# A change to a kernel

A Trainium2 kernel in raw Bass. Each change is traced through the code before it is run; then its result is given, and at the end why.

## The inputs

From the reference program:

~~~python
D_MODEL = 1024
BATCH = 1
SEQ = 512
DEPTH = 1
CTX_LEN = 256
GRID_W = 64
F_GROUPS = 4
F_GROUP_DIM = 128
F_DIM = F_GROUPS * F_GROUP_DIM
NQK_HEADS = 4
NV_HEADS = 8
DK = 128
DV = 128
QK_DIM = NQK_HEADS * DK
V_DIM = NV_HEADS * DV
QKV_DIM = 2 * QK_DIM + V_DIM
CONV_K = 3
CHUNK = 64
BETA_OFF = QKV_DIM
A_OFF = BETA_OFF + 2 * NV_HEADS
GDN_IN_COLS = A_OFF + 2 * NV_HEADS
Z_OFF = GDN_IN_COLS
F_OFF = Z_OFF + V_DIM
GA_OFF = F_OFF + F_DIM
GB_OFF = GA_OFF + D_MODEL
IN_COLS = GB_OFF + D_MODEL
N_EXPERTS = 32
TOP_K = 4
D_EXPERT = D_MODEL
SWIGLU_ALPHA = 1.702
SWIGLU_LIMIT = 7.0
MOE_BLOCK = 128
EPS = 1e-6
DEPTH_2 = 2
HEAD_DIM = 64
NA_HEADS = 4
SW_HEADS = 6
SW_KV_HEADS = 2
AX_HEADS = 6
AX_KV_HEADS = 2
MIX_WIDTH = (NA_HEADS + SW_HEADS + AX_HEADS) * HEAD_DIM
NA_WIN_ROWS = 8
NA_WIN_COLS = 16
SW_RADIUS = 128
BLOCK = 128
T5_BUCKETS = 32
T5_MAX_DIST = 128
ROPE_THETA = 10000.0
FFN_HIDDEN = ((8 * D_MODEL + 3 * 256 - 1) // (3 * 256)) * 256
IN_WIDTH = sum(IN_SPLITS)
def setup_inputs(seed=0):
    out = dict(first_inputs(seed))
    for name, value in second_inputs(seed + 1).items():
        if name != "x":
            out[name + "_2"] = value
    return out
def setup_inputs(seed=0):
    import zlib
    import numpy as np
    out = dict(_drawn_inputs(seed))
    spreads = {}
    factors = {'ctx': 8.0,
     'c_ctx': 8.0,
     'norm1_g': 3.558,
     'gdn_norm_g': 5.773,
     'b_router': 5.091,
     'b_gate': 8.0,
     'b_up': 8.0,
     'b_down': 8.0,
     'g_attn_2': 8.0,
     'rpb_na_2': 7.161,
     'sink_sw_2': 8.0,
     't5_table_2': 8.0,
     'gq_ax_2': 8.0,
     'gk_ax_2': 8.0,
     'g_group_2': 8.0,
     'g_ffn_2': 8.0,
     'g_final_2': 5.451}
    for name, (base, spread) in spreads.items():
        noise = np.random.default_rng([zlib.crc32(name.encode()), seed]).standard_normal(out[name].shape)
        drawn = base * np.exp(spread * noise) if base else spread * noise
        out[name] = __import__('jax').numpy.asarray(drawn.astype(out[name].dtype))
    for name, factor in factors.items():
        out[name] = (out[name] * factor).astype(out[name].dtype)
    return out
~~~

## The kernel

This version passes the check below. Parts that the changes do not touch are left out, as marked.

~~~python
from contextlib import ExitStack
import numpy as np
import concourse.bass as bass
from concourse import mybir
F32 = mybir.dt.float32
F32R = mybir.dt.float32r
I32 = mybir.dt.int32
U32 = mybir.dt.uint32
ACT = mybir.ActivationFunctionType
ALU = mybir.AluOpType
AX = mybir.AxisListType
P = 128
D = 1024
KD = D // P
SEQ = 512
NT = SEQ // P
CTX = 256
NC = CTX // P
# ... lines 19 to 22 left out
NQK, NV, DH = 4, 8, 128
QKV = (2 * NQK + NV) * DH
# ... lines 25 to 30 left out
NE, TOPK = 32, 4
# ... lines 32 to 41 left out
NEG = -1e30
FIRST_SEM = 180
LEVELS = 7
class Pair:
    def __init__(self, hi, lo):
        self.hi, self.lo = hi, lo
# ... lines 48 to 52 left out
    nc.tensor.matmul(out, lhs.hi, rhs.hi, start=start, stop=False)
    nc.tensor.matmul(out, lhs.hi, rhs.lo, start=False, stop=False)
    return nc.tensor.matmul(out, lhs.lo, rhs.hi, start=False, stop=stop)
class Shared:
    pass
class Stage:
    def __init__(self, nc, name, sems, rings=(), pool_dma=()):
        self.nc, self.name, self.sems, self.rings, self.pool_dma = nc, name, sems, rings, pool_dma
# ... lines 61 to 76 left out
    def sb(self, name, shape, dtype=F32):
        return self.stack.enter_context(self.nc.sbuf_tensor(f"{self.name}_{name}", shape, dtype))
    def block(self):
        self.blk = self.stack.enter_context(ExitStack())
        return self.blk.enter_context(self.nc.Block())
# ... lines 82 to 105 left out
        blk = st.block()
# ... lines 107 to 130 left out
        def _(pool):
            for i, (bias, na, nb) in enumerate(((b_mod, I["norm1_g"][0], I["norm2_g"][0]),
                                                (I["b_mod_2"][0], I["g_attn_2"][0], I["g_ffn_2"][0]),
                                                (I["b_mod_2"][1], I["g_attn_2"][1], I["g_ffn_2"][1]))):
                pool.dma_start(g.bcol[:, i], bias.rearrange("(u p k) -> p u k", u=6, k=KD)).then_inc(s["norms"], 16)
                pool.dma_start(g.ng[:, i, 0, :], column(na)).then_inc(s["norms"], 16)
                pool.dma_start(g.ng[:, i, 1, :], column(nb)).then_inc(s["norms"], 16)
            pool.wait_ge(s["norms"], 9 * 16)
# ... lines 139 to 176 left out
                    nc.vector.tensor_tensor(WP.lo[:, i % RP], W[:, i % RAW], WP.hi[:, i % RP].bitcast(F32), ALU.subtract).then_inc(s["lo"], 1)
# ... lines 178 to 197 left out
        self.base = 0
# ... lines 199 to 211 left out
        self.sources, self.at, self.mod_at, self.mods = [], [], [], mods
# ... lines 213 to 251 left out
        self.before = [sum(steps[:i]) for i in range(len(steps) + 1)]
# ... lines 253 to 255 left out
    def tiles(self, st, acc):
        self.s = st.s
        self.acc = st.sb("bacc", [P, 2, D]) if acc is None else acc
        self.na = self.acc.shape[1]
# ... lines 260 to 316 left out
def norm_stage(nc, g, name, src, tiles, gain, shift, dst, rows_out=None, begin=None, load=None, known=False):
    T = tiles * P
# ... lines 319 to 328 left out
        blk = st.block()
# ... lines 330 to 368 left out
                    nc.vector.tensor_tensor(dst.lo[:, k, :], full[:, k % F, 0:T], dst.hi[:, k, :].bitcast(F32), ALU.subtract).then_inc(s["lo"], 1)
# ... lines 370 to 373 left out
        def _(pe):
            for t in range(tiles):
                pe.wait_ge(s["xn"], t + 1)
                for k in range(KD):
                    last = nc.tensor.transpose(g.PS[:, k, t * P:(t + 1) * P], xn[:, t, k::KD], g.ident[:, :])
                    if t == tiles - 1:
                        last.then_inc(s["tr"], 1)
# ... lines 381 to 392 left out
                sp.wait_ge(s["st"], 16 * tiles)
# ... lines 394 to 397 left out
    def tiles(self, st):
        pass
# ... lines 400 to 407 left out
def linear_stage(nc, g, name, lhs, kc, tiles, nchunks, who, evac, stream, following=None, extra=None, after=None, residual=None, side=None,
                 banks=None, last_loads=None):
# ... lines 410 to 430 left out
        blk = st.block()
# ... lines 432 to 453 left out
        def _(pool):
            side.pool(pool)
# ... lines 456 to 541 left out
class ScanColumns(Side):
# ... lines 543 to 546 left out
    def tiles(self, st):
        self.s = st.s
# ... lines 549 to 569 left out
class SumColumns(Side):
# ... lines 571 to 573 left out
    def tiles(self, st):
        self.s = st.s
# ... lines 576 to 600 left out
def qkv_stage(nc, g, I, uT, uTc, qkvT, scratch):
# ... lines 602 to 604 left out
    NCH = NC + NT
    H2 = 2 * NV
    T = CTX + SEQ
# ... lines 608 to 610 left out
    with Stage(nc, "qkv", ["hi", "lo", "small", "tw", "cw", "zero", "mm", "pad", "tap", "con", "silu",
# ... lines 612 to 625 left out
        at = 0
# ... lines 627 to 633 left out
        xa, ab, ex, ln, dif = [part(NCH * H2).rearrange("p (c n) -> p c n", n=H2) for _ in range(5)]
        ea = part(H2)
# ... lines 636 to 651 left out
        blk = st.block()
# ... lines 653 to 838 left out
        def _(dve):
# ... lines 840 to 843 left out
            def scale(n):
# ... lines 845 to 865 left out
            for m in range(NM):
# ... lines 867 to 875 left out
                if m == 5:
# ... lines 877 to 885 left out
                    nc.vector.tensor_tensor(rb, g.PS[0:SW_H, 7, :], mk, ALU.add).then_inc(s["t5add"], 1)
                if m == 7:
                    dve.wait_ge(s["gmm"], 1)
                    nc.vector.tensor_copy(g.cols[:, 1], gcp).then_inc(s["gc"], 1)
                    dve.wait_ge(s["gc"], 1)
                    nc.vector.tensor_tensor(dif, gep, g.cols[:, 1], ALU.subtract).then_inc(s["v"], 1)
# ... lines 892 to 904 left out
                for q, (out, inp, tap) in enumerate(mixed):
# ... lines 906 to 909 left out
                    ins = nc.vector.scalar_tensor_tensor(out=out, in0=inp, scalar=w, in1=out, op0=ALU.mult, op1=ALU.add)
                    if q == len(mixed) - 1:
                        ins.then_inc(s["con"], 1)
                    else:
                        ins.then_inc(s["tap"], 1)
                        n += 1
                        seen[kind] = n
                if m == 10:
                    dve.wait_ge(s["rt"], 1)
# ... lines 919 to 1111 stand in the diff
        NCH = NC + NT
        groups = [(c, q) for c in range(NCH) for q in range(3)]
        def place(n):
            c, q = groups[n]
            return g.ktok[:, c] if q == 0 else qkvT[:, NQK + 4 * q:NQK + 4 * q + 4, c * P:(c + 1) * P]
        @blk.gpsimd
        def _(pool):
            nc.gpsimd.memset(g.x[:, :, :], 0.0).then_inc(s["z"], 1)
# ... lines 1120 to 1125 stand in the diff
        def _(pe):
            for n, (c, q) in enumerate(groups):
                if n >= 8:
                    pe.wait_ge(s["dve"] if n % 2 else s["act"], (n - 8) // 2 + 1)
                for j in range(4):
                    last = nc.tensor.transpose(g.PS[:, n % 8, j * P:(j + 1) * P], qkvT[:, NQK + 4 * q + j, c * P:(c + 1) * P], g.ident[:, :])
                last.then_inc(s["tr"], 1)
        @blk.scalar
        def _(act):
            for n in range(0, len(groups), 2):
                act.wait_ge(s["tr"], n + 1)
                nc.scalar.copy(place(n), g.PS[:, n % 8, :].rearrange("p (j n) -> p j n", n=P)).then_inc(s["act"], 1)
        @blk.vector
        def _(dve):
            for n in range(1, len(groups), 2):
                dve.wait_ge(s["tr"], n + 1)
                nc.vector.tensor_copy(place(n), g.PS[:, n % 8, :].rearrange("p (j n) -> p j n", n=P)).then_inc(s["dve"], 1)
def fourier_stage(nc, g, w_in, dft_feat, dft_seq, uT, FT, following, o, rows):
    with Stage(nc, "fft", ["cs", "cl", "rows", "hi", "lo", "mm", "f", "g", "ga", "gd", "o", "oh", "sq", "ss", "rt", "rc"], [("w", NG)]) as st:
# ... lines 1145 to 1155 left out
        blk = st.block()
# ... lines 1157 to 1194 left out
        def _(act):
# ... lines 1196 to 1211 left out
            for gr in range(NG):
                act.wait_ge(s["o"], gr + 1)
                nc.scalar.copy(FT.hi[:, gr, :], g.PS[:, gr, :]).then_inc(s["oh"], 1)
        @blk.vector
        def _(dve):
            for gr in range(NG):
                dve.wait_ge(s["hi"], gr + 1)
                nc.vector.tensor_tensor(WP.lo[:, gr], W[:, gr], WP.hi[:, gr].bitcast(F32), ALU.subtract).then_inc(s["lo"], 1)
            for t in range(NT):
                dve.wait_ge(s["sq"], t + 1)
                nc.vector.reduce_sum(ss[:, t, :], sq[:, t % 2], AX.X).then_inc(s["ss"], 1)
# ... lines 1223 to 1230 left out
            for gr in range(NG):
                dve.wait_ge(s["oh"], gr + 1)
                nc.vector.tensor_tensor(FT.lo[:, gr, :], g.PS[:, gr, :], FT.hi[:, gr, :].bitcast(F32), ALU.subtract)
def first_half(nc, g, I, C, scratch):
    def into(stack):
        return lambda name, shape, dtype=F32: stack.enter_context(nc.sbuf_tensor(name, shape, dtype))
    def halves(v, off=0):
        return [v[:, :, off + h * BANK:off + (h + 1) * BANK] for h in range(2)]
    def copy_out(dst):
        def out(e, c, t, bank):
            at = dst[:, t, c * BANK:(c + 1) * BANK]
            return nc.scalar.copy(at, bank) if e == "act" else nc.vector.tensor_copy(at, bank)
        return out
    win = I["w_in"][0]
# ... lines 1245 to 1251 stand in the diff
            g.cols = sb("cols", [P, 5, NC + NT, 2 * NV])
            g.lg = sb("lg", [P, NC + NT, 2 * NV])
            g.gcT = sb("gcT", [2 * NV, CTX + SEQ])
            g.selrow = sb("selrow", [2 * NV, 2 * NV, P])
            qkvT = sb("qkvT", [P, QKV // P, CTX + SEQ])
            with ExitStack() as m2:
                uTc = pair(into(m2), "uTc", [P, KD, CTX])
                norm_stage(nc, g, "nc", C, NC, g.gain[:, 0, 1, :], g.modcol[:, 0:KD, 1], uTc, load=(g.cum[:, :, :], I["t_cum"]))
                norm_stage(nc, g, "nx", g.x, NT, g.gain[:, 0, 0, :], g.modcol[:, 0:KD, 0], uT)
# ... lines 1261 to 1276 stand in the diff
        m1, m2 = g.mods[0], g.mods[1]
        ya = Stream(linear_pieces(halves(I["w_fourier_out"][0].rearrange("(k p) n -> p k n", p=P)), NG))
        zg = Stream(linear_pieces(halves(wv, Z_OFF) + halves(wv, GA_OFF) + halves(wv, GB_OFF), KD),
# ... lines 1280 to 1312 left out
def shape_tables():
    i = np.arange(P)
    ident = np.eye(P, dtype=np.float32)
    cum = np.stack([(i[:, None] <= i[None, :]), (i[:, None] >= i[None, :])], axis=1).astype(np.float32)
    lev = np.zeros((P, 2, LEVELS, P), np.float32)
# ... lines 1318 to 1323 left out
    selrow = np.zeros((2 * NV, 2 * NV, P), np.float32)
# ... lines 1325 to 1330 left out
    scale = 1.0 / np.sqrt(SEQ * P)
    seq = (np.stack([np.cos(b), -np.sin(b)], axis=1) * scale).astype(np.float32)
    return {"t_ident": ident, "t_cum": cum, "t_levels": lev, "t_selrow": selrow, "t_dft_feat": feat, "t_dft_seq": seq}
def common(nc, ctx, I):
    def sb(name, shape, dtype=F32):
        return ctx.enter_context(nc.sbuf_tensor(name, shape, dtype))
# ... lines 1337 to 1342 stand in the diff
    g.ones = sb("ones", [P, P])
    g.eps = sb("eps", [P, 1])
    g.onecol = sb("onecol", [P, 1])
    g.modcol = sb("modcol", [P, 6 * KD, 2])
    g.gain = sb("gain", [P, 2, 2, KD])
    g.gates = sb("gates", [P, 4, D])
# ... lines 1349 to 1363 left out
    with Stage(nc, "c0", ["ld"]) as st:
        blk = st.block()
        @blk.sync
        def _(sp):
            sp.dma_start(g.ident[:, :], I["t_ident"]).then_inc(st.s["ld"], 16)
            sp.wait_ge(st.s["ld"], 16)
        @blk.vector
        def _(dve):
            nc.vector.memset(g.ones[:, :], 1.0)
            nc.vector.memset(g.eps[:, :], EPS)
            nc.vector.memset(g.onecol[:, :], 1.0)
    return g
def router_stage(nc, g, I, h2T, slot_tok, r):
    with Stage(nc, "rt", ["ld", "mm", "lg", "v8", "i8", "idf", "nv", "ex", "rc", "oh", "mask", "pos", "nb", "sc", "dst", "pr", "sl",
# ... lines 1378 to 1394 left out
        mask = st.sb("mask", [P, NT, NE])
        nb = st.sb("nb", [P, NE])
        end = st.sb("end", [P, NE])
        base = st.sb("base", [P, NE])
# ... lines 1399 to 1406 left out
        blk = st.block()
# ... lines 1408 to 1446 left out
        def _(act):
            act.wait_ge(s["nv"], 1)
            for t in range(NT):
                nc.scalar.activation(ex[:, t, :], v8[:, t, 0:TOPK], ACT.Exp, bias=nv[:, t:t + 1], accum_out=sm[:, t:t + 1]).then_inc(s["ex"], 1)
        @blk.vector
        def _(dve):
            B4 = [P, NT, TOPK, NE]
# ... lines 1454 to 1483 left out
            nc.vector.tensor_tensor_scan(end[:, :], g.ones[:, 0:NE], nb[:, :], 0.0, ALU.mult, ALU.add).then_inc(s["sc"], 1)
            dve.wait_ge(s["sc"], 1)
            nc.vector.tensor_tensor(base[:, :], end[:, :], nb[:, :], ALU.subtract).then_inc(s["sc"], 1)
# ... lines 1487 to 1526 left out
        blk = st.block()
# ... lines 1528 to 1725 left out
                nc.vector.tensor_tensor(WP.lo[:, c % RP], W[:, c % RAW], WP.hi[:, c % RP].bitcast(F32), ALU.subtract).then_inc(s["lo"][c % RP], 1)
# ... lines 1727 to 1792 left out
        blk = st.block()
        items = [(t, k) for t in range(NT) for k in range(TOPK)]
        @blk.scalar
        def _(act):
            for t in range(NT):
                act.wait_ge(s["done"], t + 1)
                square_root(nc, g, act, t, junk[:, :], s["sq"])
        @blk.gpsimd
        def _(pool):
            for n, (t, k) in enumerate(items):
                if n >= R:
                    pool.wait_ge(s["acc"], n - R + 1)
                nc.gpsimd.indirect_dma_start(yg[:, n % R, :], None, ybuf,
                                             bass.IndirectOffsetOnAxis(ap=r.slot[:, t, k:k + 1], axis=0)).then_inc(s["y"][n % R], 16)
# ... lines 1807 to 1828 left out
        gr = st.sb("gr", [P, D])
        blk = st.block()
# ... lines 1831 to 1841 left out
            def _(act):
                for t in range(NT):
                    act.wait_ge(s["m"], t + 1)
                    square_root(nc, g, act, t, junk[:, :], s["sq"])
        @blk.vector
        def _(dve):
            nc.vector.reciprocal(rs[:, :], g.root[:, :]).then_inc(s["rs"], 1)
            dve.wait_ge(s["rs"], 1)
            dve.wait_ge(s["ld"], 16)
            for t in range(NT):
                nc.vector.scalar_tensor_tensor(out=g.x[:, t, :], in0=g.x[:, t, :], scalar=rs[:, t:t + 1], in1=gr[:, :], op0=ALU.mult, op1=ALU.mult).then_inc(s["m"], 1)
def moe(nc, g, I, scratch):
    with ExitStack() as ctx:
        def sb(name, shape, dtype=F32):
            return ctx.enter_context(nc.sbuf_tensor(name, shape, dtype))
# ... lines 1857 to 1874 left out
NA_WIN_R, NA_WIN_C = 8, 16
# ... lines 1876 to 1878 left out
    L = 2 * NA_WIN_R - 1
# ... lines 1880 to 1889 left out
        blk = st.block()
        x = pj[:, :, AX_OFF:AX_OFF + NH * HD].rearrange("p t (h d) -> p t h d", d=HD)
        @blk.gpsimd
        def _(pool):
            for v in (vv.hi, vv.lo):
                nc.gpsimd.memset(v[:, :, :].bitcast(F32), 0.0)
            pool.wait_ge(s["tab"], 16 * (1 + 2 * NA_H))
            for h in range(NA_H):
                nc.gpsimd.tensor_tensor(g.natab[:, h], g.natab[:, h], mk[:, None, :].to_broadcast([P, NDR, GRID_W]), ALU.add)
# ... lines 1899 to 1912 left out
        def _(act):
            for t in range(NT):
                nc.scalar.activation(sq[:, t], x[:, t], ACT.Square).then_inc(s["sq"], 1)
            act.wait_ge(s["ss"], NT)
            nc.scalar.activation(rt[:, :, :], ss[:, :, :], ACT.Sqrt, bias=g.eps[:, 0:1], scale=1.0 / HD).then_inc(s["rt"], 1)
# ... lines 1918 to 1980 left out
        blk = st.block()
        cols = []
# ... lines 1983 to 1993 left out
        def _(pool):
            for c, (kind, i) in enumerate(cols):
                if c >= DUP:
                    pool.wait_ge(s["tr"], c - DUP + 1)
                off = key_at(i) if kind == "k" else query_at(i)
                nc.gpsimd.tensor_copy(twice[:, c % DUP], pj[:, :, None, off:off + HD].to_broadcast([P, NT, 2, HD])).then_inc(s["two"], 1)
# ... lines 2000 to 2024 left out
                    nc.vector.tensor_tensor(ks.lo[:, i, :], g.PS[:, c % 8, :], ks.hi[:, i, :].bitcast(F32), ALU.subtract).then_inc(s["lo"], 1)
# ... lines 2026 to 2033 left out
def attention_stage(nc, g, name, free, qs, ks, vv, sink, gg, hT, following):
    N = HEADS * NT
    SLOT, AT = SEQ + 4, 4
    def keys(n):
        hh, t = divmod(n, NT)
        if NA_H <= hh < NA_H + SW_H:
            return max(0, t - 1), min(NT, t + 2)
        return 0, NT
# ... lines 2042 to 2056 left out
    with Stage(nc, name, ["ld", "nk", "sk", "zf", "sc", "bs", "ex", "rd", "na", "nd", "tr", "ph", "pl", "hd", "pv", "y", "ss", "rt", "rs",
                          "fu", "hh"]) as st:
        s = st.s
        pT = pair(st.sb, "pT", [P, 2, NT, 2 * P])
        room = free[:, :, :].rearrange("p t n -> p (t n)")
        sc = room[:, 0:4 * SLOT].rearrange("p (s n) -> p s n", n=SLOT)
# ... lines 2063 to 2070 left out
        blk = st.block()
# ... lines 2072 to 2079 left out
        def _(sp):
            sp.dma_start(sk[:, :], sink.to_broadcast([P, SW_H])).then_inc(s["ld"], 16)
            sp.wait_ge(s["bs"], (NA_H + SW_H) * NT)
            following.begin(sp, g.ring)
# ... lines 2084 to 2107 left out
                    nc.tensor.matmul(out, q, ks.lo[:, i, k0 * P:k1 * P], start=False, stop=True).then_inc(s["sc"], 1)
# ... lines 2109 to 2249 left out
    u, at = divmod(p, 7)
# ... lines 2251 to 2255 left out
    with Stage(nc, name, ["hi", "done", "gu", "sl", "ha", "hh", "hl"] + (mods.sems if mods else [])) as st:
# ... lines 2257 to 2262 left out
        blk = st.block()
        @blk.sync
        def _(sp):
            stream.feed(sp, ring, s["done"], following)
# ... lines 2267 to 2323 left out
        blk = st.block()
        @blk.sync
        def _(sp):
            stream.feed(sp, ring, s["done"], following)
# ... lines 2328 to 2374 left out
    st = Shared()
    rest = ModUnits(nc, g, [(g.mods[1], u) for u in (3, 4, 5)]) if l == 0 else None
    st.pj = Stream(linear_pieces(columns(I["w_in_2"][l].rearrange("(p k) n -> p k n", k=KD), IN2), KD), rest, evenly(3 * KD, 13))
    st.wo = Stream(linear_pieces(columns(I["w_o_2"][l].rearrange("(k p) n -> p k n", p=P), D), KD))
    st.fu = Stream(ffn_up_pieces(I["w_gu_2"][l]), ModUnits(nc, g, [(following, u) for u in range(6)]) if following else None, one_by_one)
    st.fd = Stream(ffn_down_pieces(I["w_down_2"][l]))
    return st
def layer(nc, g, I, l, scratch, streams):
# ... lines 2383 to 2392 left out
    with ExitStack() as ctx:
        def sb(name, shape, stack=ctx):
            return stack.enter_context(nc.sbuf_tensor(named(name), shape, F32))
        hT = pair(lambda n, shape, dtype: ctx.enter_context(nc.sbuf_tensor(n, shape, dtype)), named("lhT"), [P, KD, SEQ])
        norm_stage(nc, g, named("n2"), g.x, NT, g.gain[:, 0, 0, :], g.modcol[:, 0:KD, 0], hT, begin=None if l else mine.pj, known=True)
        with ExitStack() as att:
            def part(name, shape, dtype):
                return att.enter_context(nc.sbuf_tensor(name, shape, dtype))
# ... lines 2401 to 2436 left out
def more_tables():
# ... lines 2438 to 2447 left out
    mask = np.where(n <= P, 0.0, NEG).astype(np.float32)[None, :]
# ... lines 2449 to 2460 left out
def build_program(nc, I, out):
    def dram(name, shape, dtype=F32):
        return nc.dram_tensor(name, shape, dtype, kind="Internal").ap()
# ... lines 2464 to 2469 stand in the diff
    scratch.pad = [dram(f"s_pad{l}", (NA_H * (2 * NA_WIN_R - 1), P)) for l in range(LAYERS)]
    scratch.padrep = [dram(f"s_padrep{l}", (GRID_W, NA_H * (2 * NA_WIN_R - 1) * P)) for l in range(LAYERS)]
    with ExitStack() as ctx:
        g = common(nc, ctx, I)
        C = g.gates[:, 0:NC, :]
        g.lev = g.gates[:, 2:4, :].rearrange("p d (l n) -> p d l n", n=P)
# ... lines 2476 to 2493 left out
    I = {k[3:]: nc.dram_tensor(k, v.shape, _mybir.dt.from_np(v.dtype), kind="ExternalInput").ap() for k, v in arrays.items()}
# ... lines 2495 to 2498 left out
~~~

## The check

Each version is built for the chip and then run in the instruction-level simulator with its race detector on. The run must end, and the outputs must be finite and agree with the reference within bounds. A version can fail by a data race, a semaphore race, a deadlock, NaN or inf, wrong values, a read of memory that it has not written, or a refusal by the build. The simulator fills memory that was never written with NaN and refuses most reads of bytes that still belong to an earlier tile. The race detector takes semaphore waits and drains, with what follows from them, as order. Queue order serves between TensorE's matmuls and transposes, except in the row-tile case below; on another engine it does not order a compute instruction's write after an earlier compute instruction's read, whatever the distance. It also counts as data races, when nothing orders them, two engines on one PSUM bank and 32-partition quadrant, reads included; two matmuls from different row tiles of one tiling mode into one bank and quadrant; and two Pool instructions in which different Q7 cores both read or both write the same 16 partitions, the cores being counted from each operand's start partition. A wait on an engine's compute instruction covers its earlier compute instructions. Most reads of SBUF or PSUM bytes last written under another tensor's name are refused, padding included.

## Change 1, to the kernel above

~~~diff
--- before.py
+++ after.py
@@ -919,193 +919,292 @@
                     nc.vector.reciprocal(rc[:, :], rt).then_inc(s["rc"], 1)
             for n in range(8, 2 * NQ):
                 scale(n)
-def scan_step(nc, g, name, cf, cb, qkvT, oacc, want_o):
-    chunk = (cf, cb)
-    BT = [(d, h) for d in range(2) for h in range(2)]
-    with Stage(nc, name, ["gr", "kT", "kn", "dif", "abs", "e", "er", "kk", "kq", "L", "A1", "A2", "qd", "bv",
-                          "pm", "x", "t", "pP", "pX", "pT", "ks", "r", "u", "us", "o", "kv", "col"]) as st:
+def scan_stage(nc, g, qkvT, oacc, uT, kept):
+    STEPS = [(i, NC - 1 - i) for i in range(NC)] + [(i, 2 * NC + NT - 1 - i) for i in range(NC, NC + NT)]
+    NSTEP, TOP = len(STEPS), LEVELS - 1
+    BT = [(b, b // 2, b % 2) for b in range(4)]
+    B4 = [P, 4, P]
+    with Stage(nc, "sc", ["gr", "dif", "abs", "e", "er", "kk", "kq", "L", "A1", "A2", "qd", "bv", "p0", "xm", "x0", "tm", "t0",
+                          "pP", "pm", "pX", "x", "pT", "t", "ks", "r", "u", "us", "o", "oe", "kv", "S", "back"]) as st:
         s = st.s
-        B4 = [P, 4, P]
-        kT = st.sb("kT", [P, 2, 4, P])
-        ktok = st.sb("ktok", [P, 2, 4, P])
+        own = [st.sb(name, [P, 4, 4, P]) for name in ("ea", "eb", "er", "L")]
+        X2 = st.sb("X", [P, 4, 4, P])
+        Pm = st.sb("Pm", [P, 4, 4, P])
         bv = st.sb("bv", [P, 2, 8, P])
-        ea = st.sb("ea", [P, 4, 4, P])
-        eb = st.sb("eb", [P, 4, 4, P])
-        er = st.sb("er", [P, 4, 4, P])
-        L = st.sb("L", [P, 4, 4, P])
-        Pm = st.sb("Pm", [P, 4, 4, P])
-        X = g.gates[:, 0:2, :].rearrange("p a (b j n) -> p (a b) j n", j=4, n=P)
-        T = ea
-        col = st.sb("col", [P, 5, 2, NV])
+        lent = [nc.alloc_sbuf_tensor_at("sc_lent_" + name, [P, 4, 4, P], F32, offset=uT.base + 4 * 4 * P * 4 * n)
+                for n, name in enumerate(("ea", "eb", "er", "L"))]
+        X1 = g.gates[:, 0:2, :].rearrange("p a (b j n) -> p (a b) j n", j=4, n=P)
         blk = st.block()
         PS4 = g.PS[:, :, :].rearrange("p b (h n) -> p b h n", h=4)
-        toks = [bass.ds(c * P, P) for c in chunk]
-        R_, U_, US_ = Pm, L, ea
-        def q_at(d, j):
-            return qkvT[:, j, toks[d]]
+        idb = g.ident[:, None, :].to_broadcast(B4)
+        def tiles(n):
+            return own if n % 2 else lent
+        def ea(n):
+            return tiles(n)[0]
+        def eb(n):
+            return tiles(n)[1]
+        def er(n):
+            return tiles(n)[2]
+        def L(n):
+            return tiles(n)[3]
+        def X(n):
+            return X2 if n % 2 else X1
+        def want(n):
+            return n >= NC
+        def toks(n, d):
+            return slice(STEPS[n][d] * P, (STEPS[n][d] + 1) * P)
+        def col(n, q, d, h, j=None):
+            at = d * NV + 4 * h
+            chunk = STEPS[n][d]
+            return g.cols[:, q, chunk, at:at + 4] if j is None else g.cols[:, q, chunk, at + j:at + j + 1]
+        @blk.gpsimd
+        def _(pool):
+            def ahead(n):
+                m = 4 * (n - NC)
+                for b, d, h in BT:
+                    if want(n):
+                        pool.wait_ge(s["e"], 4 * n + b + 1)
+                        nc.gpsimd.tensor_tensor(eb(n)[:, b], ea(n)[:, b], g.cum[:, d:d + 1, :].to_broadcast(B4), ALU.mult).then_inc(s["A1"], 1)
+                for b, d, h in BT:
+                    if want(n):
+                        pool.wait_ge(s["er"], m + b + 1)
+                        q = qkvT[:, 2 * h:2 * h + 2, toks(n, d)]
+                        for r in range(2):
+                            nc.gpsimd.tensor_tensor(er(n)[:, b, r::2, :], er(n)[:, b, r::2, :], q, ALU.mult).then_inc(s["qd"], 1)
+                for b, d, h in BT:
+                    pool.wait_ge(s["L"], 16 * n + 4 * b + 4)
+                    if want(n):
+                        pool.wait_ge(s["A1"], m + b + 1)
+                    mask = g.lev[:, 1 - d, 0:1, :].to_broadcast(B4)
+                    nc.gpsimd.tensor_tensor(ea(n)[:, b], L(n)[:, b], mask, ALU.mult).then_inc(s["tm"], 1)
+                    pool.wait_ge(s["tm"], 4 * n + b + 1)
+                    nc.gpsimd.tensor_tensor(ea(n)[:, b], idb, ea(n)[:, b], ALU.subtract).then_inc(s["t0"], 1)
+                for b, d, h in BT:
+                    pool.wait_ge(s["xm"], 4 * n + b + 1)
+                    nc.gpsimd.tensor_tensor(X(n)[:, b], idb, X(n)[:, b], ALU.subtract).then_inc(s["x0"], 1)
+            ahead(0)
+            for i in range(NSTEP):
+                if i == NSTEP - 1:
+                    pool.wait_ge(s["kv"], 4 * i)
+                    for half in range(2):
+                        pool.dma_start((uT.hi, uT.lo)[half][:, :, :], kept[half]).then_inc(s["back"], 16)
+                if i:
+                    pool.wait_ge(s["r"], 16 * i)
+                for d in range(2):
+                    beta = g.cols[:, 0, STEPS[i][d], d * NV:(d + 1) * NV, None].to_broadcast([P, 8, P])
+                    nc.gpsimd.tensor_tensor(bv[:, d], qkvT[:, 2 * NQK:, toks(i, d)], beta, ALU.mult).then_inc(s["bv"], 1)
+                if i + 1 < NSTEP:
+                    ahead(i + 1)
+            pool.wait_ge(s["back"], 32)
+        @blk.tensor
+        def _(pe):
+            def sums(n, b):
+                if n > 1:
+                    pe.wait_ge(s["S"], 16 * (n - 2) + 4 * b + 4)
+                for j in range(4):
+                    last = nc.tensor.matmul(PS4[:, 2 * b + 1, j, :], g.selrow[:, 4 * b + j, :], g.gcT[:, toks(n, b // 2)], start=True, stop=True)
+                last.then_inc(s["gr"], 1)
+            def keys(n, d):
+                pe.wait_ge(s["dif"], 4 * n + d + 1)
+                if want(n):
+                    pe.wait_ge(s["er"], 4 * (n - NC) + d + 1)
+                for j in range(4):
+                    k = qkvT[:, NQK + j, toks(n, d)]
+                    last = nc.tensor.matmul(PS4[:, 2 * d + 1, j, :], k, k, start=True, stop=True)
+                last.then_inc(s["kk"], 1)
+            def queries(n, d):
+                pe.wait_ge(s["dif"], 4 * n + d + 3)
+                pe.wait_ge(s["er"], 4 * (n - NC) + d + 3)
+                for j in range(4):
+                    last = nc.tensor.matmul(PS4[:, 2 * d + 5, j, :], qkvT[:, NQK + j, toks(n, d)], qkvT[:, j, toks(n, d)], start=True, stop=True)
+                last.then_inc(s["kq"], 1)
+            def turn(n, b):
+                pe.wait_ge(s["L"], 16 * n + (16 if b else 8))
+                if want(n) and b >= 2:
+                    pe.wait_ge(s["A2"], 4 * (n - NC) + 2 * (b - 1))
+                if not want(n):
+                    pe.wait_ge(s["dif"], 4 * n + b + 1)
+                for j in range(4):
+                    last = nc.tensor.transpose(PS4[:, 2 * b + 1, j, :], L(n)[:, b, j, :], g.ident[:, :])
+                last.then_inc(s["p0"], 1)
+            for b in range(4):
+                sums(0, b)
+            for d in range(2):
+                keys(0, d)
+            for b in range(4):
+                turn(0, b)
+            for i in range(NSTEP):
+                n, m = i + 1, 4 * (i - NC)
+                ahead = n < NSTEP
+                for lv in range(1, LEVELS):
+                    for b in range(4):
+                        if lv == 1:
+                            pe.wait_ge(s["x0"], 4 * i + b + 1)
+                            if i and want(i - 1):
+                                pe.wait_ge(s["oe"], m - 4 + b + 1)
+                        else:
+                            pe.wait_ge(s["x"], 4 * (TOP * i + lv - 2) + b + 1)
+                            pe.wait_ge(s["t"], 4 * ((TOP - 1) * i + lv - 2) + b + 1)
+                        for j in range(4):
+                            last = nc.tensor.matmul(PS4[:, 2 * b, j, :], L(i)[:, b, j, :], X(i)[:, b, j, :], start=True, stop=True)
+                        last.then_inc(s["pP"], 1)
+                    if ahead and lv == 1:
+                        sums(n, 0)
+                        sums(n, 1)
+                    if ahead and lv == 4:
+                        turn(n, 0)
+                        turn(n, 1)
+                    if ahead and lv == 5:
+                        turn(n, 2)
+                        turn(n, 3)
+                    for b in range(4):
+                        pe.wait_ge(s["pm"], 4 * (TOP * i + lv - 1) + b + 1)
+                        if lv == 1:
+                            pe.wait_ge(s["t0"], 4 * i + b + 1)
+                        for j in range(4):
+                            last = nc.tensor.matmul(PS4[:, 2 * b, j, :], ea(i)[:, b, j, :], Pm[:, b, j, :], start=True, stop=True)
+                        last.then_inc(s["pX"], 1)
+                    if ahead and lv == 1:
+                        sums(n, 2)
+                        sums(n, 3)
+                    if ahead and lv == 2:
+                        for d in range(2):
+                            keys(n, d)
+                        for d in range(2):
+                            if want(n):
+                                queries(n, d)
+                    if lv < TOP:
+                        for b in range(4):
+                            pe.wait_ge(s["x"], 4 * (TOP * i + lv - 1) + b + 1)
+                            for j in range(4):
+                                last = nc.tensor.transpose(PS4[:, 2 * b, j, :], X(i)[:, b, j, :], g.ident[:, :])
+                            last.then_inc(s["pT"], 1)
+                for b, d, h in BT:
+                    pe.wait_ge(s["x"], 4 * (TOP * (i + 1) - 1) + b + 1)
+                    if i:
+                        pe.wait_ge(s["S"], 16 * (i - 1) + 4 * b + 4)
+                    for j in range(4):
+                        last = nc.tensor.matmul(PS4[:, 2 * b, j, :], qkvT[:, NQK + (4 * h + j) // 2, toks(i, d)], g.S[:, 4 * b + j, :],
+                                                start=True, stop=True)
+                    last.then_inc(s["ks"], 1)
+                for b, d, h in BT:
+                    pe.wait_ge(s["r"], 16 * i + 4 * b + 4)
+                    if ahead:
+                        pe.wait_ge(s["xm"], 4 * n + b + 1)
+                    for j in range(4):
+                        last = nc.tensor.matmul(PS4[:, 2 * b + 1, j, :], X(i)[:, b, j, :], Pm[:, b, j, :], start=True, stop=True)
+                    last.then_inc(s["u"], 1)
+                for b, d, h in BT:
+                    pe.wait_ge(s["us"], 20 * i + 5 * b + 5)
+                    if want(i):
+                        pe.wait_ge(s["qd"], 2 * (m + b + 1))
+                        pe.wait_ge(s["A2"], m + b + 1)
+                        for j in range(4):
+                            nc.tensor.matmul(PS4[:, 2 * b, j, :], er(i)[:, b, j, :], g.S[:, 4 * b + j, :], start=True, stop=False)
+                            last = nc.tensor.matmul(PS4[:, 2 * b, j, :], eb(i)[:, b, j, :], L(i)[:, b, j, :], start=False, stop=True)
+                        last.then_inc(s["o"], 1)
+                    for j in range(4):
+                        last = nc.tensor.matmul(PS4[:, 2 * b + 1, j, :], g.ktok[:, STEPS[i][d], (4 * h + j) // 2, :], ea(i)[:, b, j, :],
+                                                start=True, stop=True)
+                    last.then_inc(s["kv"], 1)
         @blk.scalar
         def _(act):
-            for d in range(2):
-                nc.scalar.copy(col[:, :, d, :], g.cols[:, :, bass.ds(chunk[d], 1), d * NV:(d + 1) * NV].rearrange("p q o h -> p q (o h)")).then_inc(s["col"], 1)
-            for d in range(2):
-                nc.scalar.copy(kT[:, d], qkvT[:, NQK:2 * NQK, toks[d]]).then_inc(s["kT"], 1)
-            for b, (d, h) in enumerate(BT):
-                act.wait_ge(s["dif"], b + 1)
-                nc.scalar.activation(ea[:, b], ea[:, b], ACT.Abs).then_inc(s["abs"], 1)
-                act.wait_ge(s["abs"], b + 1)
-                nc.scalar.activation(ea[:, b], ea[:, b], ACT.Exp, scale=-1.0).then_inc(s["e"], 1)
-            for b, (d, h) in enumerate(BT):
-                nc.scalar.activation(er[:, b], PS4[:, 2 * b, :, :], ACT.Exp).then_inc(s["er"], 1)
-            for lv in range(LEVELS - 1):
+            def queries_decay(n):
                 for b in range(4):
-                    act.wait_ge(s["pT"], lv * 4 + b + 1)
-                    if lv == 0:
-                        act.wait_ge(s["L"], 4 * b + 4)
-                        act.wait_ge(s["A1"], b + 1)
-                    nc.scalar.copy(T[:, b], PS4[:, 2 * b, :, :]).then_inc(s["t"], 1)
-            for b, (d, h) in enumerate(BT):
-                act.wait_ge(s["u"], b + 1)
-                act.wait_ge(s["col"], 2)
-                nc.scalar.copy(U_[:, b], PS4[:, 2 * b + 1, :, :]).then_inc(s["us"], 1)
-                for j in range(4):
-                    nc.scalar.mul(US_[:, b, j, :], PS4[:, 2 * b + 1, j, :], col[:, 3, d, 4 * h + j:4 * h + j + 1]).then_inc(s["us"], 1)
-        @blk.gpsimd
-        def _(pool):
-            pool.wait_ge(s["col"], 2)
-            for d in range(2):
-                nc.gpsimd.tensor_tensor(bv[:, d], qkvT[:, 2 * NQK:, toks[d]], col[:, 0, d, :, None].to_broadcast([P, 8, P]), ALU.mult).then_inc(s["bv"], 1)
-            for b, (d, h) in enumerate(BT):
-                pool.wait_ge(s["e"], b + 1)
-                nc.gpsimd.tensor_tensor(eb[:, b], ea[:, b], g.cum[:, d:d + 1, :].to_broadcast(B4), ALU.mult).then_inc(s["A1"], 1)
-            for b, (d, h) in enumerate(BT):
-                pool.wait_ge(s["er"], b + 1)
-                q = qkvT[:, 2 * h:2 * h + 2, toks[d]]
-                for r in range(2):
-                    nc.gpsimd.tensor_tensor(er[:, b, r::2, :], er[:, b, r::2, :], q, ALU.mult).then_inc(s["qd"], 1)
-            for d in range(2):
-                nc.gpsimd.tensor_copy(ktok[:, d], g.ktok[:, bass.ds(chunk[d], 1), :, :].rearrange("p o j n -> p (o j) n")).then_inc(s["kn"], 1)
-        @blk.tensor
-        def _(pe):
-            for b, (d, h) in enumerate(BT):
-                for j in range(4):
-                    row = d * NV + 4 * h + j
-                    last = nc.tensor.matmul(PS4[:, 2 * b, j, :], g.selrow[:, row, :], g.gcT[:, toks[d]], start=True, stop=True)
-                last.then_inc(s["gr"], 1)
-            for d in range(2):
-                pe.wait_ge(s["kT"], d + 1)
-                for j in range(4):
-                    last = nc.tensor.matmul(PS4[:, 2 * d + 1, j, :], kT[:, d, j, :], kT[:, d, j, :], start=True, stop=True)
-                last.then_inc(s["kk"], 1)
-            for d in range(2):
-                for j in range(4):
-                    last = nc.tensor.matmul(PS4[:, 2 * d + 5, j, :], kT[:, d, j, :], q_at(d, j), start=True, stop=True)
-                last.then_inc(s["kq"], 1)
-            for lv in range(LEVELS):
-                for b, (d, h) in enumerate(BT):
-                    if lv == 0:
-                        pe.wait_ge(s["L"], 4 * b + 4)
-                        pe.wait_ge(s["er"], b + 1)
-                    else:
-                        pe.wait_ge(s["x"], (lv - 1) * 4 + b + 1)
-                        pe.wait_ge(s["t"], (lv - 1) * 4 + b + 1)
+                    act.wait_ge(s["gr"], 4 * n + b + 1)
+                    nc.scalar.activation(er(n)[:, b], PS4[:, 2 * b + 1, :, :], ACT.Exp).then_inc(s["er"], 1)
+            def decay(n):
+                for b in range(4):
+                    act.wait_ge(s["dif"], 4 * n + b + 1)
+                    nc.scalar.activation(ea(n)[:, b], ea(n)[:, b], ACT.Abs).then_inc(s["abs"], 1)
+                    act.wait_ge(s["abs"], 4 * n + b + 1)
+                    nc.scalar.activation(ea(n)[:, b], ea(n)[:, b], ACT.Exp, scale=-1.0).then_inc(s["e"], 1)
+            decay(0)
+            for i in range(NSTEP):
+                n = i + 1
+                for lv in range(1, TOP):
+                    if lv == 1 and n < NSTEP and want(n):
+                        queries_decay(n)
+                    if lv == 2 and n < NSTEP:
+                        decay(n)
+                    for b in range(4):
+                        act.wait_ge(s["pT"], 4 * ((TOP - 1) * i + lv - 1) + b + 1)
+                        nc.scalar.copy(ea(i)[:, b], PS4[:, 2 * b, :, :]).then_inc(s["t"], 1)
+                for b, d, h in BT:
+                    act.wait_ge(s["u"], 4 * i + b + 1)
+                    nc.scalar.copy(L(i)[:, b], PS4[:, 2 * b + 1, :, :]).then_inc(s["us"], 1)
                     for j in range(4):
-                        if lv:
-                            last = nc.tensor.matmul(PS4[:, 2 * b, j, :], L[:, b, j, :], X[:, b, j, :], start=True, stop=True)
-                        else:
-                            last = nc.tensor.transpose(PS4[:, 2 * b, j, :], L[:, b, j, :], g.ident[:, :])
-                    last.then_inc(s["pP"], 1)
-                for b, (d, h) in enumerate(BT):
-                    pe.wait_ge(s["pm"], lv * 4 + b + 1)
-                    if lv:
-                        if lv == 1:
-                            pe.wait_ge(s["L"], 16)
-                            pe.wait_ge(s["A2"], 4)
-                        for j in range(4):
-                            last = nc.tensor.matmul(PS4[:, 2 * b + 1, j, :], T[:, b, j, :], Pm[:, b, j, :], start=True, stop=True)
-                        last.then_inc(s["pX"], 1)
-                for b, (d, h) in enumerate(BT):
-                    if lv < LEVELS - 1:
-                        pe.wait_ge(s["x"], lv * 4 + b + 1)
-                        for j in range(4):
-                            last = nc.tensor.transpose(PS4[:, 2 * b, j, :], X[:, b, j, :], g.ident[:, :])
-                        last.then_inc(s["pT"], 1)
-            for b, (d, h) in enumerate(BT):
-                pe.wait_ge(s["pm"], LEVELS * 4 - 4 + b + 1)
-                for j in range(4):
-                    hd = d * NV + 4 * h + j
-                    last = nc.tensor.matmul(PS4[:, 2 * b, j, :], kT[:, d, (4 * h + j) // 2, :], g.S[:, hd, :], start=True, stop=True)
-                last.then_inc(s["ks"], 1)
-            for b, (d, h) in enumerate(BT):
-                pe.wait_ge(s["x"], LEVELS * 4)
-                pe.wait_ge(s["r"], 4 * b + 4)
-                for j in range(4):
-                    last = nc.tensor.matmul(PS4[:, 2 * b + 1, j, :], X[:, b, j, :], R_[:, b, j, :], start=True, stop=True)
-                last.then_inc(s["u"], 1)
-            for b, (d, h) in enumerate(BT):
-                pe.wait_ge(s["us"], 5 * b + 5)
-                pe.wait_ge(s["kn"], 2)
-                if want_o:
-                    pe.wait_ge(s["qd"], 2 * b + 2)
-                    for j in range(4):
-                        hd = d * NV + 4 * h + j
-                        nc.tensor.matmul(PS4[:, 2 * b, j, :], er[:, b, j, :], g.S[:, hd, :], start=True, stop=False)
-                        last = nc.tensor.matmul(PS4[:, 2 * b, j, :], eb[:, b, j, :], U_[:, b, j, :], start=False, stop=True)
-                    last.then_inc(s["o"], 1)
-                for j in range(4):
-                    last = nc.tensor.matmul(PS4[:, 2 * b + 1, j, :], ktok[:, d, (4 * h + j) // 2, :], US_[:, b, j, :], start=True, stop=True)
-                last.then_inc(s["kv"], 1)
+                        nc.scalar.mul(ea(i)[:, b, j, :], PS4[:, 2 * b + 1, j, :], col(i, 3, d, h, j)).then_inc(s["us"], 1)
         @blk.vector
         def _(dve):
-            dve.wait_ge(s["col"], 2)
-            for b, (d, h) in enumerate(BT):
-                dve.wait_ge(s["gr"], b + 1)
-                gc = col[:, 1, d, 4 * h:4 * h + 4, None].to_broadcast(B4)
-                nc.vector.tensor_tensor(ea[:, b], PS4[:, 2 * b], gc, ALU.subtract).then_inc(s["dif"], 1)
-            for b, (d, h) in enumerate(BT):
-                dve.wait_ge(s["kk"], d + 1)
-                dve.wait_ge(s["e"], b + 1)
+            def distance(n):
+                for b, d, h in BT:
+                    dve.wait_ge(s["gr"], 4 * n + b + 1)
+                    nc.vector.tensor_tensor(ea(n)[:, b], PS4[:, 2 * b + 1], col(n, 1, d, h)[:, :, None].to_broadcast(B4), ALU.subtract).then_inc(s["dif"], 1)
+            def products(n, b):
+                d, h = b // 2, b % 2
+                dve.wait_ge(s["kk"], 2 * n + d + 1)
+                dve.wait_ge(s["e"], 4 * n + b + 1)
                 for j in range(4):
-                    nc.vector.scalar_tensor_tensor(out=L[:, b, j, :], in0=ea[:, b, j, :], scalar=col[:, 0, d, 4 * h + j:4 * h + j + 1],
+                    nc.vector.scalar_tensor_tensor(out=L(n)[:, b, j, :], in0=ea(n)[:, b, j, :], scalar=col(n, 0, d, h, j),
                                                    in1=PS4[:, 2 * d + 1, 2 * h + j // 2, :], op0=ALU.mult, op1=ALU.mult).then_inc(s["L"], 1)
-            for lv in range(LEVELS):
-                for b, (d, h) in enumerate(BT):
-                    dve.wait_ge(s["pP"], lv * 4 + b + 1)
-                    mask = g.lev[:, d, lv:lv + 1, :].to_broadcast(B4)
-                    nc.vector.tensor_tensor(Pm[:, b], PS4[:, 2 * b], mask, ALU.mult).then_inc(s["pm"], 1)
-                for b, (d, h) in enumerate(BT):
-                    idb = g.ident[:, None, :].to_broadcast(B4)
-                    if lv:
-                        dve.wait_ge(s["pX"], (lv - 1) * 4 + b + 1)
-                        nc.vector.tensor_tensor(X[:, b], X[:, b], PS4[:, 2 * b + 1], ALU.subtract).then_inc(s["x"], 1)
-                    else:
-                        dve.wait_ge(s["pm"], b + 1)
-                        nc.vector.tensor_tensor(X[:, b], idb, Pm[:, b], ALU.subtract).then_inc(s["x"], 1)
-                if lv == 0:
-                    for b, (d, h) in enumerate(BT):
-                        dve.wait_ge(s["kq"], d + 1)
-                        dve.wait_ge(s["A1"], b + 1)
-                        for r in range(2):
-                            ins = nc.vector.tensor_tensor(eb[:, b, r::2, :], eb[:, b, r::2, :], PS4[:, 2 * d + 5, 2 * h:2 * h + 2, :], ALU.mult)
-                        ins.then_inc(s["A2"], 1)
-            for b, (d, h) in enumerate(BT):
-                dve.wait_ge(s["ks"], b + 1)
-                dve.wait_ge(s["bv"], 2)
-                if b == 0:
-                    dve.wait_ge(s["pX"], 4 * LEVELS - 4)
-                for j in range(4):
-                    nc.vector.scalar_tensor_tensor(out=R_[:, b, j, :], in0=PS4[:, 2 * b, j, :], scalar=col[:, 2, d, 4 * h + j:4 * h + j + 1],
-                                                   in1=bv[:, d, 4 * h + j, :], op0=ALU.mult, op1=ALU.add).then_inc(s["r"], 1)
-            for b, (d, h) in enumerate(BT):
-                if want_o:
-                    dve.wait_ge(s["o"], b + 1)
-                    at = oacc[:, bass.ds((chunk[d] - NC), 1), 4 * h:4 * h + 4, :].rearrange("p o h n -> p (o h) n")
-                    nc.vector.tensor_tensor(at, at, PS4[:, 2 * b], ALU.add)
-                dve.wait_ge(s["kv"], b + 1)
-                for j in range(4):
-                    hd = d * NV + 4 * h + j
-                    nc.vector.scalar_tensor_tensor(out=g.S[:, hd, :], in0=g.S[:, hd, :], scalar=col[:, 4, d, 4 * h + j:4 * h + j + 1],
-                                                   in1=PS4[:, 2 * b + 1, j, :], op0=ALU.mult, op1=ALU.add)
-def by_token_stage(nc, g, qkvT, ybuf):
+            def answers(n):
+                for b, d, h in BT:
+                    dve.wait_ge(s["kq"], 2 * (n - NC) + d + 1)
+                    dve.wait_ge(s["A1"], 4 * (n - NC) + b + 1)
+                    for r in range(2):
+                        ins = nc.vector.tensor_tensor(eb(n)[:, b, r::2, :], eb(n)[:, b, r::2, :], PS4[:, 2 * d + 5, 2 * h:2 * h + 2, :], ALU.mult)
+                    ins.then_inc(s["A2"], 1)
+            def first_level(n):
+                for b, d, h in BT:
+                    dve.wait_ge(s["p0"], 4 * n + b + 1)
+                    nc.vector.tensor_tensor(X(n)[:, b], PS4[:, 2 * b + 1], g.lev[:, d, 0:1, :].to_broadcast(B4), ALU.mult).then_inc(s["xm"], 1)
+            dve.wait_ge(g.kept, 32)
+            distance(0)
+            for b in range(4):
+                products(0, b)
+            first_level(0)
+            for i in range(NSTEP):
+                n = i + 1
+                ahead = n < NSTEP
+                for lv in range(1, LEVELS):
+                    for b, d, h in BT:
+                        dve.wait_ge(s["pP"], 4 * (TOP * i + lv - 1) + b + 1)
+                        nc.vector.tensor_tensor(Pm[:, b], PS4[:, 2 * b], g.lev[:, d, lv:lv + 1, :].to_broadcast(B4), ALU.mult).then_inc(s["pm"], 1)
+                    for b, d, h in BT:
+                        dve.wait_ge(s["pX"], 4 * (TOP * i + lv - 1) + b + 1)
+                        nc.vector.tensor_tensor(X(i)[:, b], X(i)[:, b], PS4[:, 2 * b], ALU.subtract).then_inc(s["x"], 1)
+                    if ahead and lv == 1:
+                        distance(n)
+                    if ahead and lv == 2:
+                        products(n, 0)
+                        products(n, 1)
+                    if ahead and lv == 3:
+                        products(n, 2)
+                        products(n, 3)
+                    if ahead and lv == 4 and want(n):
+                        answers(n)
+                    if ahead and lv == 5:
+                        first_level(n)
+                dve.wait_ge(s["bv"], 2 * i + 2)
+                for b, d, h in BT:
+                    dve.wait_ge(s["ks"], 4 * i + b + 1)
+                    for j in range(4):
+                        nc.vector.scalar_tensor_tensor(out=Pm[:, b, j, :], in0=PS4[:, 2 * b, j, :], scalar=col(i, 2, d, h, j),
+                                                       in1=bv[:, d, 4 * h + j, :], op0=ALU.mult, op1=ALU.add).then_inc(s["r"], 1)
+                if i == NC:
+                    dve.wait_ge(g.cleared, 16)
+                for b, d, h in BT:
+                    if want(i):
+                        dve.wait_ge(s["o"], 4 * (i - NC) + b + 1)
+                        at = oacc[:, STEPS[i][d] - NC, 4 * h:4 * h + 4, :]
+                        nc.vector.tensor_tensor(at, at, PS4[:, 2 * b], ALU.add).then_inc(s["oe"], 1)
+                    dve.wait_ge(s["kv"], 4 * i + b + 1)
+                    for j in range(4):
+                        hd = 4 * b + j
+                        nc.vector.scalar_tensor_tensor(out=g.S[:, hd, :], in0=g.S[:, hd, :], scalar=col(i, 4, d, h, j),
+                                                       in1=PS4[:, 2 * b + 1, j, :], op0=ALU.mult, op1=ALU.add).then_inc(s["S"], 1)
+def by_token_stage(nc, g, qkvT, ybuf, uT, kept):
     with Stage(nc, "bt", ["tr", "act", "dve", "z", "zero"]) as st:
         s = st.s
         blk = st.block()
@@ -1120,6 +1219,8 @@
             nc.gpsimd.memset(g.S[:, :, :], 0.0)
         @blk.sync
         def _(sp):
+            for half in range(2):
+                sp.dma_start(kept[half], (uT.hi, uT.lo)[half][:, :, :].bitcast(F32)).then_inc(g.kept, 16)
             sp.wait_ge(s["z"], 1)
             sp.dma_start(ybuf.rearrange("(b p) d -> p b d", p=P), g.x[:, 0:1, :].to_broadcast([P, NBLK, D])).then_inc(g.cleared, 16)
         @blk.tensor
@@ -1245,7 +1346,9 @@
     wv = win.rearrange("(p k) n -> p k n", k=KD)
     oacc = g.x[:, :, :].rearrange("p t (h n) -> p t h n", n=DH)
     with ExitStack() as big:
+        base = nc.sbuf_base
         uT = pair(into(big), "uT", [P, KD, SEQ])
+        uT.base = base
         with ExitStack() as mid:
             sb = into(mid)
             g.cum = sb("cum", [P, 2, P])
@@ -1261,16 +1364,8 @@
                 qkv_stage(nc, g, I, uT, uTc, qkvT, scratch)
             g.S = sb("S", [P, 2 * NV, DH])
             g.ktok = sb("ktok", [P, NC + NT, NQK, P])
-            by_token_stage(nc, g, qkvT, scratch.ybuf)
-            with nc.Fori(0, NC) as i:
-                scan_step(nc, g, "sc", i, NC - 1 - i, qkvT, oacc, False)
-            with Stage(nc, "cz", ["none"]) as st:
-                blk = st.block()
-                @blk.sync
-                def _(sp):
-                    sp.wait_ge(g.cleared, 16)
-            with nc.Fori(NC, NC + NT) as i:
-                scan_step(nc, g, "sx", i, 2 * NC + NT - 1 - i, qkvT, oacc, True)
+            by_token_stage(nc, g, qkvT, scratch.ybuf, uT, scratch.kept)
+            scan_stage(nc, g, qkvT, oacc, uT, scratch.kept)
         gy = into(big)("gy", [P, NT, D])
         gn = into(big)("gn", [P, 1])
         g.ring.at(into(big)("ringa", [P, RING, PIECE]))
@@ -1337,6 +1432,7 @@
     g = Shared()
     g.PS = ctx.enter_context(nc.psum_tensor("PS", [P, 8, BANK], F32))
     g.cleared = ctx.enter_context(nc.semaphore("rows_cleared"))
+    g.kept = ctx.enter_context(nc.semaphore("columns_kept"))
     g.ring = Ring(nc, ctx)
     g.x = sb("x_sb", [P, NT, D])
     g.ident = sb("ident", [P, P])
@@ -2464,6 +2560,7 @@
     scratch = Shared()
     scratch.xrows = dram("s_xrows", (SEQ, D))
     scratch.ybuf = dram("s_ybuf", (NBLK * P, D))
+    scratch.kept = [dram(f"s_kept{half}", (P, KD, SEQ)) for half in range(2)]
     scratch.slot_tok = dram("s_slot", (NBLK * P, 1), U32)
     scratch.rb = dram("s_rb", (SW_H, RB))
     scratch.rbrep = dram("s_rbrep", (P, SW_H * RB))
~~~

### Trace

1. The hunks, in order.
   - `scan_step` becomes `scan_stage`: Python-unrolled, 6 steps (NC=2, NT=4). Step n+1 is prepared during step n. Tiles alternate between `own` (odd n) and `lent` (even n, laid over uT). Even PSUM banks 2b carry the inverse chain, and odd banks 2b+1 carry sums, keys, queries, turn, u and kv. There are 32 semaphores.
   - `by_token_stage` gains two SP DMAs uT -> `kept`, counted on `g.kept`.
   - `first_half` records `uT.base` and drops both `Fori` loops and the `cz` stage that waited on `g.cleared`.
   - `common` adds the semaphore `g.kept`; `build_program` adds the DRAM tensors `kept`.

2. Space and overlay. Removed per partition: kT 4, ktok 4, bv 8 and five 8 KiB tiles, 56 KiB plus `col`. Added: `own` 32, X 8, Pm 8, bv 8, 56 KiB. The lent tiles are 4 × 8192 B = 32 KiB, and uT hi+lo is 2 × 8×512×4 B = 32 KiB. Sizes agree. The body of `pair` is left out, so contiguity of hi and lo is not shown.

3. Is uT saved before it is overwritten? The first lent write is `distance(0)` into `ea(0)`, behind `dve.wait_ge(g.kept, 32)`, the full count of two DMAs. ACT writes `ea(0)` after `dif`, Pool after `e` or `L`, and `er(2)` comes a step later, so all descend from that wait.

4. Is uT restored safely? At i=5 Pool waits `kv` >= 20, all four increments of steps 0 to 4. Step 4 is the last lent step and step 5 uses `own`. PE's o and kv matmuls of step 4 are its last readers, so nothing lent remains live. The restore is issued by Pool, which is where the Trainium skill's DMA page puts a casting transfer, and Pool ends on `back` >= 32. The bytes are thus rewritten under uT's name.

5. The removed `cz` wait: `if i == NC: dve.wait_ge(g.cleared, 16)` stands before the first `oacc` write. oacc is g.x, the source of the zero-fill DMA. Closed.

6. Odd banks on PE. `sums(1,b)` overwrites bank 2b+1 last read by `first_level(0)`; PE has already waited `x0` 1..4, which follow `xm`. `sums(2,b)` waits `S` >= 4b+4, the DVE read of kv(0). `keys(n,d)` writes bank 2d+1 after `dif` 4n+d+1 and, for wanted steps, after `er` 4(n-2)+d+1. `queries` writes 2d+5 after counts d+3. `turn(n,0)` waits L 16n+8 (both readers of bank 1), and `turn(n,1)` L 16n+16. For wanted steps, turns 2 and 3 wait A2 counts 2 and 4 of that step. The write-after-read sides hold.

7. Even banks. pP at lv 1 waits `oe` of the previous wanted step; ks waits the last x; o waits `us`, after r has read the bank. For the inverse, PE writes pX after `pm`, and pT after `x`; the next pP waits `t`. Consistent.

8. Deadlock, first trips. PE does sums(0) and keys(0); DVE distance(0); ACT decay(0); DVE products(0); PE turn(0); DVE first_level(0); Pool t0 and x0; then PE lv 1. At i=1 ACT blocks in `queries_decay(2)` on `gr` up to 12. `sums(2,2)` and `sums(2,3)` follow pX lv 1, which needs only `pm` and `t0`, so ACT is released. At i=5 Pool holds bv behind kv >= 20, and DVE needs bv 12 only after level 6. No cycle.

9. Who reads bank 2b+1 after `sums(n,b)` when n is wanted? There are two engines:
   - DVE, `distance(n)`: `dve.wait_ge(s["gr"], 4 * n + b + 1)`, then reads `PS4[:, 2 * b + 1]`.
   - ACT, `queries_decay(n)`: `act.wait_ge(s["gr"], 4 * n + b + 1)`, then reads `PS4[:, 2 * b + 1, :, :]` for Exp.

   Both wait for the same producer. Does anything order them against each other?

10. Try ACT after DVE, at i=1, n=2, b=0. ACT's queue before `er(2)` holds the step-0 `us` work and the waits that lead there. Its wait on `dif` for n=2 is in `decay(2)`, called under `if lv == 2`, while `queries_decay` is called under `lv == 1`. So no `dif` >= 9 precedes the read at `gr` >= 9. The removed code had the `abs` loop with its `dif` waits ahead of all `er` activations; that order has gone.

11. Try DVE after ACT. Before `distance(2)` DVE waits pP(1, lv 1), pX(1, lv 1) and gr. PE behind those waited `x0`, `pm`, `t0`, `S`. Pool's `t0` and `x0` for step 1 come from `ahead(1)`, which has no `er` wait because `want(1)` is false. PE waits on `er` for n=2 only in `keys(2)`, at lv 2, after the sums. ACT's `t` for lv 1 of step 1 comes after `er(2)` in its queue, but PE waits for it only at lv 2. No path exists.

12. So ACT and DVE read bank 1 (and 3, 5, 7), all four quadrants, with no order either way, at n=2, 3, 4, 5. The Trainium skill's PSUM page says a ScalarE read with a VectorE read on one bank and quadrant raises `PSUM_COLLISION`, and the check counts reads. Schedule distance (DVE finishes its four x updates first) is not order.

13. Remaining places. `answers` waits kq and A1; the final `er`×q on Pool waits `er`. `col(...)[:, :, None].to_broadcast(B4)` gives [P,4,P], matching the output. These hold.

14. Weighing: the unordered ACT/DVE reads of banks 2b+1 occur in every wanted step, first during step 1 while preparing step 2. Nothing found earlier stops the build or run, and values would look right. The forecast is a data race of the PSUM-bank kind.

Verdict before the run: it fails with a data race (chance of passing: 5 in 100).

### Result

The version failed with a data race.

~~~text
PsumBankConflict: PSUM bank conflict (core 0): DVE READ(PS) and the earlier Activation READ(PS) both use PSUM bank 1, partitions 0-31, and nothing orders them: the earlier instruction is Activation instruction #228 and engine DVE is only synchronized with Activation instructions through #227.
Prior Instruction I-5872 : ACT Activation wait:S[sc_gr]>=9 out=[dt.float32@sc_lent_er_2385_set:[[2048, 128], [1, 512]]] in=[dt.float32@PS_set+512:[[4096, 128], [1, 512]], 0, 1, 0] func=ActivationFunctionType.Exp  update:S[sc_er]++1
Current Instruction I-6524 : DVE TensorTensor wait:S[sc_gr]>=9 out=[dt.float32@sc_lent_ea_2383_set:[[2048, 128], [1, 512]]] in=[dt.float32@PS_set+512:[[4096, 128], [1, 512]], dt.float32@cols_set+128:[[480, 128], [1, 4], [0, 128]]] op=AluOpType.subtract  update:S[sc_dif]++1
~~~

## Trying a fix

Trace steps 9 to 12 found this fault. Activation I-5872 is the `Exp` of `queries_decay(2)`, DVE I-6524 the subtract of `distance(2)`. Both wait for `sc_gr` >= 9 and read bank 1. ACT can wait for `dif` instead, whose increment follows the DVE read and already implies the sum.

~~~diff
--- before.py
+++ after.py
@@ -1112,5 +1112,5 @@
             def queries_decay(n):
                 for b in range(4):
-                    act.wait_ge(s["gr"], 4 * n + b + 1)
+                    act.wait_ge(s["dif"], 4 * n + b + 1)
                     nc.scalar.activation(er(n)[:, b], PS4[:, 2 * b + 1, :, :], ACT.Exp).then_inc(s["er"], 1)
             def decay(n):
~~~

For every wanted step and every b, the ACT read of bank 2b+1 now follows the DVE read, and `keys` and `queries` still wait for both before overwriting. The new risk is a deadlock, but `distance(n)` needs only `sums` and level-1 work; PE asks for `er` and level-1 `t` at level 2, so no cycle forms. Counts stay as they were. What remains is a second fault hidden by this one, in left-out lines or the uT overlay. Chance of passing: 82 in 100.

The patched version stopped with an error in the simulator.

~~~text
RuntimeError: Attempt to update semaphore #211 ex_lo2 but it's being used by a software dma
~~~

### A second try, on top of the first

The PSUM conflict is gone, so the first patch held; a fault that it hid now shows. Semaphore #211 is 31 above `FIRST_SEM = 180`, and `back` is the last of the 32 names of stage `sc`, at index 31. Likely, then, a stage numbers its semaphores upward from 180 and the next stages use the numbers again. The change's `pool.dma_start(...).then_inc(s["back"], 16)` hands that number to a software DMA. Later `ex_lo2`, by its name a compute count of a stage `ex`, updates #211 and is refused. The restore's count has to own a number that no stage takes over. `Stage` has a `pool_dma` argument, but its body is left out. A semaphore made in `common`, like `columns_kept`, needs no guess about it. The restore stays on Pool, since it goes from F32 into F32R.

~~~diff
--- before.py
+++ after.py
@@ -926,5 +926,5 @@
     B4 = [P, 4, P]
     with Stage(nc, "sc", ["gr", "dif", "abs", "e", "er", "kk", "kq", "L", "A1", "A2", "qd", "bv", "p0", "xm", "x0", "tm", "t0",
-                          "pP", "pm", "pX", "x", "pT", "t", "ks", "r", "u", "us", "o", "oe", "kv", "S", "back"]) as st:
+                          "pP", "pm", "pX", "x", "pT", "t", "ks", "r", "u", "us", "o", "oe", "kv", "S"]) as st:
         s = st.s
         own = [st.sb(name, [P, 4, 4, P]) for name in ("ea", "eb", "er", "L")]
@@ -988,5 +988,5 @@
                     pool.wait_ge(s["kv"], 4 * i)
                     for half in range(2):
-                        pool.dma_start((uT.hi, uT.lo)[half][:, :, :], kept[half]).then_inc(s["back"], 16)
+                        pool.dma_start((uT.hi, uT.lo)[half][:, :, :], kept[half]).then_inc(g.back, 16)
                 if i:
                     pool.wait_ge(s["r"], 16 * i)
@@ -996,5 +996,5 @@
                 if i + 1 < NSTEP:
                     ahead(i + 1)
-            pool.wait_ge(s["back"], 32)
+            pool.wait_ge(g.back, 32)
         @blk.tensor
         def _(pe):
@@ -1434,4 +1434,5 @@
     g.cleared = ctx.enter_context(nc.semaphore("rows_cleared"))
     g.kept = ctx.enter_context(nc.semaphore("columns_kept"))
+    g.back = ctx.enter_context(nc.semaphore("columns_back"))
     g.ring = Ring(nc, ctx)
     g.x = sb("x_sb", [P, NT, D])
~~~

`g.back` lives as long as the program, starts at 0 and is raised only by the two restoring DMAs, so the wait for 32 is still their full count and #211 is no longer tied to a software DMA. The stage drops to 31 names. The risk is the one further long-lived semaphore, whose number could meet a limit or a hand-numbered range, and a later wrong value or refused read after the overlay. The run already got past the scan, which weighs for a pass. Chance of passing: 82 in 100.

The patched version passed the check.

The run confirms both patches on this check; the patched version was not run on a chip. They cure the faults: Exp follows the DVE read, and the restore's count has its own semaphore. What is given up is Exp's freedom to run before the subtract. That #211 was `back` rests on left-out `Stage` lines, as the second try says with "likely".

## Why change 1 failed

The check's rule decides the first fault: two engines on one PSUM bank and quadrant need an order, reads included, and a shared producer count gives none. In the first kernel ACT's `dif` waits came before all `er` activations. The Trainium skill's PSUM page agrees: ScalarE and VectorE reads of one bank and quadrant raise `PSUM_COLLISION`, with mostly wrong data. A chip is harmed whenever the reads overlap; whether they do at this spacing is not run.

The second fault's rule is in the simulator's message: an engine's compute increment, like `ex_lo2` here, is refused while the semaphore is, as the message puts it, "being used by a software dma". A DMA issued from Pool is a software DMA, and the removed scan code issued none, so its stages had no such count to hand on.

The trace in hindsight. Steps 9 to 12 decided the first fault: step 9 found the two readers behind one `gr` count, step 10 closed the ACT-after-DVE path, step 11 the reverse.

Step 11 is false in one detail: PE waits on `er` for n=2 in `queries(2)` as well (counts 3 and 4), not only in `keys(2)`. Those waits also come at level 2, after the sums, so the step's conclusion stands.

Step 4 traced the order of the restore and not who owns its semaphore. Step 14's "Nothing found earlier stops the build or run" was true of the findings, yet the version held a second stop that the race hid.

Step 2 leaves the contiguity of `uT` open because `pair` is left out, and step 4's restore leans on it. The passing run of the patched version settles, for this check, the overlay, the restore counted on `g.back`, the values and the absence of deadlock.

To carry over. When a pipelining rewrite moves one engine's access to a PSUM bank ahead of the wait that used to place it after another engine's access to the same bank and quadrant, look for a path of waits or drains between the two, in either direction, even if both are reads: a shared producer count orders neither. When it adds a DMA on Pool, look also at who uses its semaphore's number afterwards.
